# A change to a kernel

A Trainium2 kernel in Tile for eight cores. Each change is traced through the code before it is run; then its result is given, and at the end why.

## The inputs

From the reference program:

~~~python
D_MODEL = 1024
BATCH = 1
SEQ = 512
DEPTH = 1
D_MIX = D_MODEL
MOBA_HEADS = 8
MOBA_HEAD_DIM = 64
D_MOBA = MOBA_HEADS * MOBA_HEAD_DIM
GMLP_GROUPS = 8
GMLP_GROUP_DIM = 64
D_GMLP = GMLP_GROUPS * GMLP_GROUP_DIM
D_IN_PROJ = 3 * D_MOBA + 2 * D_GMLP
MOBA_BLOCK = 256
MOBA_TOPK = 3
Q_CHUNK = 128
GMLP_CHUNK = 128
NUM_BUCKETS = 32
REL_MAX_DISTANCE = 128
D_FF = -(-(8 * D_MODEL) // (3 * 256)) * 256
EPS = 1e-6
NEG = -1e9
kernel_name = 'hybrid_moba_chunked_gmlp_block'
_drawn_inputs = setup_float32
def setup_float32(seed: int = 0) -> dict:
    key = jax.random.key(0)
    ks = jax.random.split(key, 16)
    def nrm(k, shape, scale):
        return jax.random.normal(k, shape, jnp.float32) * scale
    return {
        'x': nrm(ks[0], (BATCH, SEQ, D_MODEL), 1.0),
        'rel_bias': nrm(ks[1], (NUM_BUCKETS, MOBA_HEADS), 0.3),
        'norm_mix': 1.0 + nrm(ks[2], (DEPTH, D_MODEL), 0.05),
        'w_in': nrm(ks[3], (DEPTH, D_MODEL, D_IN_PROJ), D_MODEL ** -0.5),
        'gmlp_ln_g': 1.0 + nrm(ks[4], (DEPTH, D_GMLP), 0.05),
        'gmlp_ln_b': nrm(ks[5], (DEPTH, D_GMLP), 0.02),
        'w_spatial': nrm(ks[6], (DEPTH, GMLP_GROUPS, GMLP_CHUNK, GMLP_CHUNK), GMLP_CHUNK ** -0.5),
        'b_spatial': 1.0 + nrm(ks[7], (DEPTH, GMLP_GROUPS, GMLP_CHUNK), 0.1),
        'out_norm_b': 1.0 + nrm(ks[8], (DEPTH, D_MOBA), 0.05),
        'out_norm_a': 1.0 + nrm(ks[9], (DEPTH, D_GMLP), 0.05),
        'w_out': nrm(ks[10], (DEPTH, D_MIX, D_MODEL), D_MIX ** -0.5),
        'norm_ffn': 1.0 + nrm(ks[11], (DEPTH, D_MODEL), 0.05),
        'w_gate': nrm(ks[12], (DEPTH, D_MODEL, D_FF), D_MODEL ** -0.5),
        'w_up': nrm(ks[13], (DEPTH, D_MODEL, D_FF), D_MODEL ** -0.5),
        'w_down': nrm(ks[14], (DEPTH, D_FF, D_MODEL), D_FF ** -0.5),
        'norm_final': 1.0 + nrm(ks[15], (D_MODEL,), 0.05),
    }
def setup_float32(seed=0):
    import zlib
    import numpy as np
    out = dict(_drawn_inputs(seed))
    spreads = {}
    factors = {'gmlp_ln_g': 3.917, 'gmlp_ln_b': 21.745}
    for name, (base, spread) in spreads.items():
        noise = np.random.default_rng([zlib.crc32(name.encode()), seed]).standard_normal(out[name].shape)
        drawn = base * np.exp(spread * noise) if base else spread * noise
        out[name] = __import__('jax').numpy.asarray(drawn.astype(out[name].dtype))
    for name, factor in factors.items():
        out[name] = (out[name] * factor).astype(out[name].dtype)
    return out
def setup_inputs():
    return {k: jnp.asarray(v).astype(jnp.bfloat16) for k, v in setup_float32(0).items()}
~~~

## The kernel

This version passes the check below.

~~~python
import math
from contextlib import ExitStack
import ml_dtypes
import numpy as np
import concourse.bass as bass
from concourse import mybir
from concourse.kernels.custom_comms.mesh import (
    tile_mesh_allgather_device,
    tile_mesh_alltoall_device,
)
ALU = mybir.AluOpType
ACT = mybir.ActivationFunctionType
AX = mybir.AxisListType
BF = mybir.dt.bfloat16
F32 = mybir.dt.float32
GROUPS = [list(range(8))]
ALL = ("core_a", "core_b", "hbm")
EPS = 1e-6
NEG = -1e9
def input_shard_spec():
    return {
        "rel_bias": (None, ALL),
        "gmlp_ln_g": (None, ALL),
        "gmlp_ln_b": (None, ALL),
        "w_spatial": (None, ALL, None, None),
        "b_spatial": (None, ALL, None),
        "w_gate": (None, None, ALL),
        "w_up": (None, None, ALL),
        "w_down": (None, ALL, None),
    }
def bucket_onehot():
    w = np.arange(640)
    dist = 511 - w
    n = np.maximum(dist, 0)
    nf = np.maximum(n, 16).astype(np.float32)
    large = 16 + (
        np.log(nf / np.float32(16)) / np.float32(math.log(128 / 16)) * np.float32(16)
    ).astype(np.int32)
    bucket = np.where(n < 16, n, np.minimum(large, 31))
    oh = np.zeros((33, 640), np.float32)
    oh[bucket, w] = 1.0
    oh[:, dist < 0] = 0.0
    oh[32, dist < 0] = NEG
    return oh.astype(ml_dtypes.bfloat16)
def const_bf16():
    c = np.zeros((128, 386), np.float32)
    p = np.arange(128)
    c[p, p] = 1.0
    c[p, 128 + 127 - p] = 1.0
    c[:, 256:384] = p[None, :] >= p[:, None]
    c[:64, 384] = 1.0 / 512
    c[64:, 385] = 1.0 / 512
    return c.astype(ml_dtypes.bfloat16)
def const_f32():
    p = np.arange(128)
    c = np.zeros((128, 160), np.float32)
    c[:, :128] = (p[:, None] % 32 == p[None, :] % 32) / 1024.0
    c[:, 128:] = (p[:, None] % 32 == np.arange(32)[None, :]) / 4.0
    return c
MT = [(0, 128), (128, 128), (256, 96)]
EXPSET = "exp_and_others"
def kernel(tc, ins, outs):
    nc = tc.nc
    out = outs[0]
    x = ins["x"][0]
    onehot_d = nc.inline_tensor(bucket_onehot(), name="bucket_onehot")
    cbf_d = nc.inline_tensor(const_bf16(), name="const_bf")
    cf_d = nc.inline_tensor(const_f32(), name="const_f")
    E = mybir.EngineType
    with ExitStack() as es:
        sb = es.enter_context(tc.sbuf_pool(name="sb", bufs=1))
        pp = es.enter_context(tc.psum_pool(name="pp", bufs=7))
        ps1 = es.enter_context(tc.psum_pool(name="ps1", bufs=1))
        es.enter_context(
            tc.manual_schedule(engines={E.PE, E.Activation, E.DVE, E.SP})
        )
        misc = ps1.tile([128, 512], F32, name="misc")
        def T(shape, dt, name):
            return sb.tile(shape, dt, name=name)
        def bank(name):
            return pp.tile([128, 512], F32, name=name, tag="bank")
        def small(name):
            return misc[:, 0:256]
        def mm(o, l, r, start=True, stop=True, **kw):
            nc.tensor.matmul(o, l, r, start=start, stop=stop, **kw)
        q2 = nc.scalar
        gq = nc.gpsimd
        xt = [T([128, 1024], BF, f"xt{i}") for i in range(4)]
        w_sb = T([128, 8, 320], BF, "w_sb")
        wv = ins["w_in"][0].rearrange("(k p) (c h j) -> p k c h j", p=128, c=5, h=8)
        def load_x(i):
            return (q2 if i < 2 else nc.sync).dma_start(out=xt[i][:], in_=x[128 * i : 128 * i + 128, :])
        load_x(0)
        cbf = T([128, 386], BF, "cbf")
        q2.dma_start(out=cbf[:, 0:128], in_=cbf_d[:, 0:128])
        load_x(1)
        nc.scalar.preload_act_table(ACT.Gelu_apprx_tanh)
        ident, anti, triu = cbf[:, 0:128], cbf[:, 128:256], cbf[:, 256:384]
        sel = cbf[:, 384:386]
        grows = T([8, 128], BF, "grows")
        gq.dma_start(out=grows[:], in_=ins["norm_mix"][0].rearrange("(k p) -> k p", p=128))
        tblc = T([33, 1], BF, "tblc")
        oh = T([33, 640], BF, "oh")
        gq.dma_start(out=tblc[0:32, :], in_=ins["rel_bias"][:, :])
        pid = nc.sync.partition_id()
        nc.sync.dma_start(out=oh[:], in_=onehot_d[:, :])
        def load_w(slot, c):
            nc.sync.dma_start(
                out=w_sb[:, :, 64 * slot : 64 * slot + 64],
                in_=wv[:, :, c, bass.ds(pid, 1), :].rearrange("p k o j -> p k (o j)"),
            )
        xr = [T([128, 256], BF, f"xr{h}") for h in range(2)]
        late = []
        DEPTH = 3
        def load_late(o, i):
            d = nc.sync.dma_start(out=o, in_=i)
            late.append(d.ins)
            if len(late) > DEPTH:
                tc.add_manual_dep(
                    d.ins, late[-1 - DEPTH].name,
                    mybir.DependencyInfo(mybir.DependencyClass.Sync, mybir.DependencyReason.DATA),
                    reason="bound the loads in flight",
                )
        rb = T([128, 5], BF, "rb")
        toep = T([128, 512], BF, "toep")
        dr = es.enter_context(tc.tile_pool(name="dr", bufs=1, space=bass.MemoryType.DRAM))
        rb_d = dr.tile([1, 640], BF, name="rb_d")
        def store_bias():
            nc.sync.dma_start(out=rb_d[:].rearrange("o (b p) -> p (o b)", p=128), in_=rb[:])
        def load_toep():
            src = rb_d[:]
            nc.sync.dma_start(out=toep[:], in_=bass.AP(src.tensor, src.offset, [[1, 128], [1, 512]]))
        growf = T([8, 128], BF, "growf")
        gfT = T([128, 8], F32, "gfT")
        gfin = T([128, 256], BF, "gfin")
        wo = T([128, 8, 1024], BF, "wo")
        wov = ins["w_out"][0].rearrange("(h r d) n -> h d r n", h=2, r=8)
        wg = T([128, 8, 352], BF, "wg")
        wu = T([128, 8, 352], BF, "wu")
        wd = T([128, 3, 1024], BF, "wd")
        def load_xr_piece(h, j):
            nc.sync.dma_start(
                out=xr[h][32 * j : 32 * j + 32, :],
                in_=x[bass.ds(pid * 32 + 256 * h, 32), 256 * j : 256 * j + 256],
            )
        def load_gain_piece(t, src, j):
            nc.sync.dma_start(
                out=t[32 * j : 32 * j + 32, :],
                in_=src[256 * j : 256 * j + 256].unsqueeze(0).broadcast_to([32, 256]),
            )
        def load_rest():
            wos = [
                (wo[64 * hh : 64 * hh + 64, r0 : r0 + 2, :], wov[hh, :, r0 : r0 + 2, :])
                for r0 in range(0, 8, 2)
                for hh in range(2)
            ]
            for n, (o, i) in enumerate(wos):
                load_late(o, i)
                load_small(1 if small_loads else 0)
                if n % 2:
                    load_xr_piece(0, n // 2)
            for k0 in range(0, 8, 4):
                for t, nm in ((wg, "w_gate"), (wu, "w_up")):
                    load_late(
                        t[:, k0 : k0 + 4, :],
                        ins[nm][0].rearrange("(k p) n -> p k n", p=128)[:, k0 : k0 + 4, :],
                    )
            for m, (o, sz) in enumerate(MT):
                load_late(wd[0:sz, m, :], ins["w_down"][0, o : o + sz, :])
                load_xr_piece(1, m)
            load_xr_piece(1, 3)
            for j in range(4):
                load_gain_piece(gfin, ins["norm_final"], j)
        wsp = T([128, 128], BF, "wsp")
        bsp = T([1, 128], BF, "bsp")
        lnb = T([1, 64], BF, "lnb")
        lng = T([128, 64], BF, "lng")
        growo = T([8, 128], BF, "growo")
        cf = T([128, 160], F32, "cf")
        pair, selt = cf[:, 0:128], cf[:, 128:160]
        small_loads = [
            (cbf[:, 128:386], cbf_d[:, 128:386]),
            (wsp[:], ins["w_spatial"][0, 0]),
            (cf[:], cf_d[:, :]),
        ]
        def load_small(n):
            for _ in range(n):
                o, i = small_loads.pop(0)
                nc.sync.dma_start(out=o, in_=i)
        for o, i in (
            (lnb[:], ins["gmlp_ln_b"][0:1, :]),
            (bsp[:], ins["b_spatial"][0]),
            (lng[:], ins["gmlp_ln_g"][0:1, :].broadcast_to([128, 64])),
            (growo[:, 0:64], ins["out_norm_b"][0].rearrange("(k p) -> k p", p=64)),
            (growo[:, 64:128], ins["out_norm_a"][0].rearrange("(k p) -> k p", p=64)),
            (growf[:], ins["norm_ffn"][0].rearrange("(k p) -> k p", p=128)),
        ):
            first = gq.dma_start(out=o, in_=i)
        for stream in ("s0", "s1", "y0", "y1", "h00", "h01", "h10", "h11", "z00", "z01", "z10", "z11", "o0", "o1"):
            tc.hold_ready_signals(GROUPS, first.ins, stream=stream)
        zero = T([128, 256], BF, "zero")
        nc.vector.memset(zero[:], 0.0)
        nhalf = T([128, 2], F32, "nhalf")
        nc.vector.memset(nhalf[:], -0.5)
        ones1 = T([1, 64], BF, "ones1")
        nc.vector.memset(ones1[:], 1.0)
        onec = T([128, 1], BF, "onec")
        nc.vector.memset(onec[:], 1.0)
        ones = T([128, 128], BF, "ones")
        nc.vector.memset(ones[:], 1.0)
        nc.vector.memset(tblc[32:33, :], 1.0)
        v_sb = T([128, 4, 64], BF, "v_sb")
        def warm(n):
            ps = bank("warm")
            for _ in range(n):
                mm(ps[0:1, 0:256], zero[:, 0:1], zero[:])
        def rsqrt_pool(name, src, n):
            t = T([128, n], F32, f"{name}_t")
            nc.vector.tensor_scalar(t[:], src, EPS, None, ALU.add)
            r = T([128, n], F32, f"{name}_r")
            nc.gpsimd.tensor_tensor(r[:], t[:], nhalf[:, 0:n], ALU.pow)
            return r
        kT = T([64, 512], BF, "kT")
        gT = T([128, 8], F32, "gT")
        goT = T([128, 8], F32, "goT")
        st = [
            {"ms": T([128, 2], F32, f"ms{h}")} for h in range(2)
        ]
        def rel_bias_mm():
            bps = st[0]["bps"] = bank("bias")
            for b in range(5):
                mm(bps[:, b : b + 1], oh[:, 128 * b : 128 * b + 128], tblc[:])
        def mix_gain_mm():
            mm(misc[:, 8:16], grows[:], ident[0:8, 0:8])
        def bias_gain_out():
            nc.vector.tensor_copy(rb[:], misc[:, 0:5])
            nc.vector.tensor_copy(gT[:], misc[:, 8:16])
        def sq_act(i):
            junk = T([128, 1024], BF, f"junka{i}")
            nc.scalar.activation(
                junk[:], xt[i][:], ACT.Square, scale=1.0 / 32, accum_out=st[i // 2]["ms"][:, i % 2 : i % 2 + 1]
            )
        def sq_dve(i):
            junk = T([128, 1024], BF, f"junkb{i}")
            nc.vector.scalar_tensor_tensor(
                junk[:], xt[i][:], 1.0 / 1024, xt[i][:],
                ALU.mult, ALU.mult, accum_out=st[i // 2]["ms"][:, i % 2 : i % 2 + 1],
            )
        def x_rstd(h):
            s = st[h]
            s["rs"] = T([128, 2], F32, f"rs{h}")
            me = s["me"] = T([128, 2], F32, f"me{h}")
            nc.vector.tensor_scalar(me[:], s["ms"][:], EPS, None, ALU.add)
            nc.gpsimd.tensor_tensor(s["rs"][:], me[:], nhalf[:], ALU.pow)
        def x_diag(h):
            s = st[h]
            s["dg"] = T([128, 2, 128], BF, f"dg{h}")
            for c in range(2):
                (nc.vector, nc.gpsimd)[h].tensor_scalar(
                    s["dg"][:, c, :], ident, s["rs"][:, c : c + 1], None, ALU.mult
                )
        def x_bcast(h):
            s = st[h]
            s["ps_rbc"] = bank(f"ps_rbc{h}")
            for c in range(2):
                mm(s["ps_rbc"][:, 128 * c : 128 * c + 128], ones[:], s["dg"][:, c, :])
        def x_bcast_out(h):
            s = st[h]
            s["rbc"] = T([128, 256], BF, f"rbc{h}")
            nc.scalar.copy(s["rbc"][:], s["ps_rbc"][:, 0:256])
        def transposes(h, c):
            if c == 0:
                st[h]["hT"] = T([128, 8, 256], BF, f"hT{h}")
            for kh in range(2):
                ps = st[h][f"ps_t{c}{kh}"] = bank(f"ps_t{h}{c}{kh}")
                for k in range(4):
                    kk = 4 * kh + k
                    mm(ps[:, 128 * k : 128 * k + 128], xt[2 * h + c][:, 128 * kk : 128 * kk + 128], ident)
        def transposes_out(h, c, kh, on_act):
            hT = st[h]["hT"]
            psv = st[h][f"ps_t{c}{kh}"][:].rearrange("p (k t) -> p k t", k=4)
            if on_act:
                for k in range(4):
                    kk = 4 * kh + k
                    nc.scalar.activation(
                        hT[:, kk, 128 * c : 128 * c + 128], psv[:, k, :], ACT.Copy, scale=gT[:, kk : kk + 1]
                    )
            else:
                nc.vector.tensor_tensor(
                    hT[:, 4 * kh : 4 * kh + 4, 128 * c : 128 * c + 128], psv,
                    gT[:, 4 * kh : 4 * kh + 4].unsqueeze(2).broadcast_to([128, 4, 128]), ALU.mult,
                )
        KO = (0, 1, 2, 3, 4, 5, 6, 7)
        def proj_tok(h, name, o):
            hT = st[h]["hT"]
            ps = bank(f"ps_{name}{h}")
            for c in range(2):
                for n, k in enumerate(KO):
                    mm(ps[:, 64 * c : 64 * c + 64], hT[:, k, 128 * c : 128 * c + 128], w_sb[:, k, o : o + 64],
                       n == 0, n == 7)
            st[h]["ps_" + name] = ps
        def proj_u(h):
            hT = st[h]["hT"]
            ps = bank(f"ps_u{h}")
            for n, k in enumerate(KO):
                mm(ps[64:128, 0:256], w_sb[:, k, 128:192], hT[:, k, :], n == 0, n == 7, tile_position=(0, 64))
            st[h]["ps_u"] = ps
        def proj_qk(h):
            hT = st[h]["hT"]
            ps = bank(f"ps_qk{h}")
            for n, k in enumerate(KO):
                mm(ps[:, 0:256], w_sb[:, k, 0:128], hT[:, k, :], n == 0, n == 7)
            st[h]["ps_qk"] = ps
        def ln_stats(h):
            s = st[h]
            gz2 = T([128, 2, 64], F32, f"gz2{h}")
            for c in range(2):
                nc.vector.scalar_tensor_tensor(
                    gz2[:, c, :], s["gz"][:, c, :], 1.0 / 512, s["gz"][:, c, :], ALU.mult, ALU.mult,
                    accum_out=s["stt"][:, 2 + c : 3 + c],
                )
            sta = s["sta"] = T([128, 8, 4], F32, f"lnsta{h}")
            tile_mesh_allgather_device(
                tc, sta[:], s["stt"][:], "R p f -> S p R f", replica_groups=GROUPS, stream=f"s{h}"
            )
        def z_out(h):
            s = st[h]
            s["gz"] = T([128, 2, 64], F32, f"gz{h}")
            s["stt"] = T([128, 4], F32, f"lnst{h}")
            for c in range(2):
                nc.scalar.activation(
                    s["gz"][:, c, :], s["ps_z"][:, 64 * c : 64 * c + 64], ACT.Gelu_apprx_tanh,
                    scale=s["rs"][:, c : c + 1], accum_out=s["stt"][:, c : c + 1],
                )
        def u_scale(h):
            s = st[h]
            s["us"] = T([128, 256], F32, f"us{h}")
            nc.vector.tensor_tensor(
                s["us"][64:128, :], s["ps_u"][64:128, 0:256], s["rbc"][64:128, :], ALU.mult
            )
        def u_out(h):
            s = st[h]
            s["uT"] = T([128, 256], BF, f"uT{h}")
            nc.scalar.activation(s["uT"][64:128, :], s["us"][64:128, :], ACT.Gelu_apprx_tanh)
        GC = math.sqrt(2 / math.pi)
        GQ = math.sqrt(0.044715)
        class gelu_tanh_z:
            def __init__(self, h):
                self.s = st[h]
                self.x = self.s["ps_z"][:, 0:128]
                self.t = T([128, 128], F32, f"gezt{h}")
                self.k = T([128, 4], F32, f"gezk{h}")
                s = self.s
                s["gz"] = T([128, 2, 64], F32, f"gz{h}")
                s["stt"] = T([128, 4], F32, f"lnst{h}")
                s["eps"] = T([128, 2], F32, f"lneps{h}")
            def scales(self):
                s = self.s
                nc.vector.tensor_scalar(self.k[:, 0:2], s["rs"][:], GQ, None, ALU.mult)
                nc.vector.tensor_scalar(self.k[:, 2:4], s["rs"][:], GC, None, ALU.mult)
                nc.vector.tensor_scalar(s["eps"][:], s["me"][:], 4 * EPS, None, ALU.mult)
            def a(self):
                for c in range(2):
                    o = slice(64 * c, 64 * c + 64)
                    nc.scalar.activation(self.t[:, o], self.x[:, o], ACT.Square, scale=self.k[:, c : c + 1])
            def b(self):
                nc.vector.scalar_tensor_tensor(self.t[:], self.t[:], 1.0, self.x, ALU.add, ALU.mult)
            def c(self):
                for c in range(2):
                    o = slice(64 * c, 64 * c + 64)
                    nc.scalar.activation(self.t[:, o], self.t[:, o], ACT.Tanh, scale=self.k[:, 2 + c : 3 + c])
            def d(self):
                s = self.s
                for c in range(2):
                    o = slice(64 * c, 64 * c + 64)
                    nc.vector.scalar_tensor_tensor(
                        s["gz"][:, c, :], self.t[:, o], 1.0, self.x[:, o], ALU.add, ALU.mult,
                        accum_out=s["stt"][:, c : c + 1],
                    )
        class gelu_tanh_u:
            def __init__(self, h):
                self.s = st[h]
                self.x = self.s["us"][64:128, :]
                self.t = T([128, 256], F32, f"geut{h}")
            def a(self):
                nc.scalar.activation(self.t[64:128, :], self.x, ACT.Square, scale=GQ)
            def b(self):
                t = self.t[64:128, :]
                nc.vector.scalar_tensor_tensor(t, t, 1.0, self.x, ALU.add, ALU.mult)
            def c(self):
                t = self.t[64:128, :]
                nc.scalar.activation(t, t, ACT.Tanh, scale=GC)
            def d(self):
                u = self.s["uT"] = T([128, 256], F32, "uT1")
                nc.vector.scalar_tensor_tensor(u[64:128, :], self.t[64:128, :], 1.0, self.x, ALU.add, ALU.mult)
        def qk_out(h):
            s = st[h]
            qT = s["qT"] = T([64, 256], BF, f"qT{h}")
            nc.vector.scalar_tensor_tensor(
                qT[:], s["ps_qk"][0:64, 0:256], 0.125, s["rbc"][0:64, :], ALU.mult, ALU.mult
            )
            nc.vector.tensor_tensor(
                kT[:, 256 * h : 256 * h + 256], s["ps_qk"][64:128, 0:256], s["rbc"][64:128, :], ALU.mult
            )
        def v_out(h):
            s = st[h]
            for c in range(2):
                o, i, r = v_sb[:, 2 * h + c, :], s["ps_v"][:, 64 * c : 64 * c + 64], s["rs"][:, c : c + 1]
                if h == 0:
                    nc.vector.tensor_scalar(o, i, r, None, ALU.mult)
                else:
                    nc.scalar.activation(o, i, ACT.Copy, scale=r)
        def scores(h, c):
            s = st[h]
            i = 2 * h + c
            n = 128 * (i + 1)
            ps = bank(f"ps_s{i}")[:, 0:n]
            mm(ps, anti, toep[:, 512 - n : 512], True, False)
            mm(ps, s["qT"][:, 128 * c : 128 * c + 128], kT[:, 0:n], False, True)
            s[f"ps_s{c}"] = ps
        def softmax(h, c):
            s = st[h]
            i = 2 * h + c
            n = 128 * (i + 1)
            nm = T([128, 1], F32, f"nm{i}")
            nc.vector.tensor_reduce(nm[:], s[f"ps_s{c}"], AX.X, ALU.max, negate=True)
            P = T([128, n], BF, f"P{i}")
            sm = T([128, 1], F32, f"sm{i}")
            nc.scalar.activation(P[:], s[f"ps_s{c}"], ACT.Exp, bias=nm[:], accum_out=sm[:])
            s[f"P{c}"], s[f"sm{c}"] = P, sm
        def p_diag(h, c):
            s = st[h]
            i = 2 * h + c
            rs = T([128, 1], F32, f"rsm{i}")
            nc.vector.reciprocal(rs[:], s[f"sm{c}"][:])
            dg = T([128, 128], BF, f"dgp{i}")
            nc.vector.tensor_scalar(dg[:], ident, rs[:], None, ALU.mult)
            s[f"dgp{c}"] = dg
        def p_trans(h, c):
            s = st[h]
            i = 2 * h + c
            n = 128 * (i + 1)
            ps_p = bank(f"ps_p{i}")[:, 0:n]
            for b in range(i + 1):
                mm(ps_p[:, 128 * b : 128 * b + 128], s[f"P{c}"][:, 128 * b : 128 * b + 128], s[f"dgp{c}"][:])
            s[f"ps_p{c}"] = ps_p
        def p_out(h, c, copy):
            n = 128 * (2 * h + c + 1)
            st[h][f"PT{c}"] = T([128, n], BF, f"PT{2 * h + c}")
            copy(st[h][f"PT{c}"][:], st[h][f"ps_p{c}"])
        def pv(h, c):
            s = st[h]
            i = 2 * h + c
            if c == 0:
                s["ps_y"] = bank(f"ps_y{h}")
            for b in range(i + 1):
                mm(s["ps_y"][0:64, 128 * c : 128 * c + 128], v_sb[:, b, :],
                   s[f"PT{c}"][:, 128 * b : 128 * b + 128], b == 0, b == i)
        def y_out(h, copy):
            s = st[h]
            yv = s["ysend"][:].rearrange("p s t -> p (s t)")
            copy(yv[0:64, :], s["ps_y"][0:64, 0:256])
        def gmlp_center(h):
            s = st[h]
            mv = T([128, 4], F32, f"mv{h}")
            nc.vector.tensor_reduce(mv[:], s["sta"][:].rearrange("p r f -> p f r"), AX.X, ALU.add)
            m2 = T([128, 2], F32, f"m2{h}")
            nc.vector.scalar_tensor_tensor(
                m2[:], mv[:, 0:2], 1.0 / (512 * 512), mv[:, 0:2], ALU.mult, ALU.mult
            )
            mu = T([128, 2], F32, f"mu{h}")
            nc.vector.tensor_scalar(mu[:], mv[:, 0:2], 1.0 / 512, None, ALU.mult)
            var = T([128, 2], F32, f"var{h}")
            for c in range(2):
                nc.vector.scalar_tensor_tensor(
                    var[:, c : c + 1], mv[:, 2 + c : 3 + c], m2[:, c : c + 1], m2[:, c : c + 1],
                    ALU.max, ALU.subtract,
                )
            s.update(mu=mu, var=var)
        def gmlp_rstd(h):
            s = st[h]
            if h == 0:
                s["rstd"] = rsqrt_pool("rstd0", s["var"][:], 2)
            else:
                nc.vector.tensor_tensor(s["var"][:], s["var"][:], s["eps"][:], ALU.add)
                s["rstd"] = T([128, 2], F32, "rstd1")
                nc.gpsimd.tensor_tensor(s["rstd"][:], s["var"][:], nhalf[:], ALU.pow)
        def gmlp_zb(h):
            s = st[h]
            mu = s["mu"]
            zb = T([128, 2, 64], BF, f"zb{h}")
            for c in range(2):
                nc.vector.scalar_tensor_tensor(
                    zb[:, c, :], s["gz"][:, c, :], mu[:, c : c + 1], lng[:], ALU.subtract, ALU.mult
                )
            s["zb"] = zb
        def gmlp_scale(h):
            s = st[h]
            s["wr"] = T([128, 2, 128], BF, f"wr{h}")
            for c in range(2):
                nc.vector.tensor_scalar(s["wr"][:, c, :], wspT[:], s["rstd"][:, c : c + 1], None, ALU.mult)
        def gmlp_mix(h):
            s = st[h]
            s["ysend"] = T([128, 8, 32], BF, f"ysend{h}")
            for c in range(2):
                o = misc[64:128, 256 + 128 * c : 384 + 128 * c]
                mm(o, lnb[:], rsum[:], True, False, tile_position=(0, 64))
                mm(o, ones1[:], bsp[:], False, False, tile_position=(0, 64))
                mm(o, s["zb"][:, c, :], s["wr"][:, c, :], False, True, tile_position=(0, 64))
        def gmlp_out(h):
            s = st[h]
            yv = s["ysend"][:].rearrange("p s t -> p (s t)")
            if h == 0:
                nc.vector.tensor_tensor(yv[64:128, :], s["uT"][64:128, :], misc[64:128, 256:512], ALU.mult)
            else:
                nc.vector.scalar_tensor_tensor(
                    yv[64:128, :], s["uT"][64:128, :], 0.5, misc[64:128, 256:512], ALU.mult, ALU.mult
                )
        def send_y(h):
            s = st[h]
            Y = T([128, 8, 32], BF, f"Y{h}")
            tile_mesh_alltoall_device(tc, Y[:], s["ysend"][:], replica_groups=GROUPS, stream=f"y{h}")
            s["Y"] = Y
        def outproj_in(h):
            s = st[h]
            Y = s["Y"]
            Yg = T([128, 8, 32], BF, f"Yg{h}")
            nc.vector.tensor_tensor(
                Yg[:], Y[:], goT[:].unsqueeze(2).broadcast_to([128, 8, 32]), ALU.mult
            )
            sq = T([128, 8, 32], BF, f"sq{h}")
            nc.scalar.activation(sq[:], Y[:], ACT.Square)
            s.update(Yg=Yg, sq=sq)
        def outproj_norm(h):
            for r in range(8):
                for j in range(4):
                    mm(misc[32 * j : 32 * j + 32, 0:2], st[h]["sq"][:, r, :], sel, r == 0, r == 7,
                       tile_position=(0, 32 * j))
        def outproj_mm(h):
            s = st[h]
            s["psb"] = bank(f"psb{h}")
            s["psa"] = bank(f"psa{h}")
            for r in range(8):
                for j in range(4):
                    for hh, ps in ((0, s["psb"]), (1, s["psa"])):
                        mm(
                            ps[32 * j : 32 * j + 32, 0:256], s["Yg"][64 * hh : 64 * hh + 64, r, :],
                            wo[64 * hh : 64 * hh + 64, r, 256 * j : 256 * j + 256],
                            r == 0, r == 7, tile_position=(64 * hh, 32 * j),
                        )
        def x1_rab(h):
            s = st[h]
            s["rab"] = rsqrt_pool(f"rab{h}", misc[:, 0:2], 2)
        def x1_a(h):
            s = st[h]
            rab = s["rab"]
            t = T([128, 256], F32, f"x1t{h}")
            nc.vector.scalar_tensor_tensor(t[:], s["psb"][:, 0:256], rab[:, 0:1], xr[h][:], ALU.mult, ALU.add)
            x1b = T([128, 256], BF, f"x1b{h}")
            nc.vector.scalar_tensor_tensor(x1b[:], s["psa"][:, 0:256], rab[:, 1:2], t[:], ALU.mult, ALU.add)
            junk = T([128, 256], BF, f"junkx{h}")
            s1 = T([128, 1], F32, f"s1{h}")
            nc.scalar.activation(junk[:], x1b[:], ACT.Square, accum_out=s1[:])
            s.update(x1t=t, x1b=x1b, s1=s1)
        def x1_full(h):
            s = st[h]
            x1 = T([128, 256], F32, f"x1{h}")
            nc.vector.scalar_tensor_tensor(
                x1[:], s["psa"][:, 0:256], s["rab"][:, 1:2], s["x1t"][:], ALU.mult, ALU.add
            )
            s["x1"] = x1
        def x1_stat(h):
            s = st[h]
            mm(misc[:, 8:9], pair, s["s1"][:])
            s["r2"] = rsqrt_pool(f"r2{h}", misc[:, 8:9], 1)
        def x1_spread(h):
            s = st[h]
            s["ps_r2"] = bank(f"ps_r2{h}")
            mm(s["ps_r2"][:, 0:32], s["r2"][:].broadcast_to([128, 128]), selt)
        def x1_diag(h):
            s = st[h]
            s["dgx"] = T([128, 128], BF, f"dgx{h}")
            nc.vector.tensor_scalar(s["dgx"][:], ident, s["r2"][:], None, ALU.mult)
        def x1_trans(h):
            s = st[h]
            s["ps_h"] = bank(f"ps_h{h}")
            for c in range(2):
                mm(s["ps_h"][:, 128 * c : 128 * c + 128], s["x1b"][:, 128 * c : 128 * c + 128],
                   ident if h == 0 else s["dgx"][:])
        def h2_gain(h):
            s = st[h]
            s["h2"] = [T([128, 4, 32], BF, f"h2{h}{g}") for g in range(2)]
            if h == 0:
                s["hg"] = [T([128, 4, 32], BF, f"hg{h}{g}") for g in range(2)]
            for g in range(2):
                o = (s["hg"] if h == 0 else s["h2"])[g]
                nc.vector.tensor_tensor(
                    o[:].rearrange("p (j c) t -> p c j t", c=2),
                    s["ps_h"][:, 0:256].rearrange("p (c j t) -> p c j t", c=2, j=4)[:, :, 2 * g : 2 * g + 2, :],
                    gfT[:].rearrange("p (j c) -> p c j", c=2)[:, :, 2 * g : 2 * g + 2]
                    .unsqueeze(3).broadcast_to([128, 2, 2, 32]),
                    ALU.mult,
                )
        def h2_out(h):
            s = st[h]
            s["H2"] = []
            for g in range(2):
                h2 = s["h2"][g]
                if h == 0:
                    nc.vector.tensor_tensor(
                        h2[:], s["hg"][g][:], s["ps_r2"][:, 0:32].unsqueeze(1).broadcast_to([128, 4, 32]), ALU.mult
                    )
                H2 = T([128, 8, 128], BF, f"H2{h}{g}")
                tile_mesh_allgather_device(
                    tc, H2[:], h2[:].rearrange("p k t -> p (k t)"), "R p f -> S p R f",
                    replica_groups=GROUPS, stream=f"h{h}{g}",
                )
                s["H2"].append(H2[:].rearrange("p r (k t) -> p k r t", k=4))
        def gu_mm(h, m, gi):
            s = st[h]
            o, sz = MT[m]
            if gi == 0:
                s["ps_gu"] = bank(f"ps_gu{h}{m}")
            for k in range(8):
                mm(s["ps_gu"][0:sz, 256 * gi : 256 * gi + 256], (wg, wu)[gi][:, k, o : o + sz], s["H2"][k // 4][:, k % 4],
                   k == 0, k == 7)
        def gu_out(h, m):
            s = st[h]
            o, sz = MT[m]
            if m == 0:
                s["f"] = T([128, 3, 256], BF, f"f{h}")
            a = T([128, 256], F32, f"a{h}{m}")
            nc.scalar.activation(a[0:sz, :], s["ps_gu"][0:sz, 0:256], ACT.Silu)
            nc.vector.tensor_tensor(s["f"][0:sz, m, :], a[0:sz, :], s["ps_gu"][0:sz, 256:512], ALU.mult)
        def gate_up(h, m):
            gu_mm(h, m, 0)
            gu_mm(h, m, 1)
            gu_out(h, m)
        def down(h, half):
            s = st[h]
            zs = T([128, 8, 4, 32], BF, f"zs{h}{half}")
            for d2 in range(2):
                ps = bank(f"ps_d{h}{half}{d2}")
                for dd in range(2):
                    dt = 4 * half + 2 * d2 + dd
                    for m, (o, sz) in enumerate(MT):
                        mm(ps[:, 256 * dd : 256 * dd + 256], wd[0:sz, m, 128 * dt : 128 * dt + 128],
                           s["f"][0:sz, m, :], m == 0, m == 2)
                src = ps[:].rearrange("p (d s t) -> p d s t", d=2, s=8)
                dst = zs[:, :, 2 * d2 : 2 * d2 + 2, :].rearrange("p s d t -> p d s t")
                if d2 == 0:
                    nc.scalar.copy(dst, src)
                else:
                    nc.vector.tensor_copy(dst, src)
            Z = T([128, 8, 128], BF, f"Z{h}{half}")
            tile_mesh_alltoall_device(
                tc, Z[:], zs[:].rearrange("p s d t -> p s (d t)"), replica_groups=GROUPS,
                stream=f"z{h}{half}",
            )
            s[f"Z{half}"] = Z
        def sum_z(h, half):
            s = st[h]
            if half == 0:
                s["ps_x"] = bank(f"ps_x{h}")
            Z = s[f"Z{half}"]
            for c in range(2):
                for r in range(8):
                    for jj in range(2):
                        j = 2 * half + jj
                        dl = 2 * jj + c
                        mm(
                            s["ps_x"][32 * j : 32 * j + 32, 128 * c : 128 * c + 128],
                            Z[:, r, 32 * dl : 32 * dl + 32], ident,
                            r == 0, r == 7, tile_position=(0, 32 * j),
                        )
        def final(h):
            s = st[h]
            x2 = T([128, 256], F32, f"x2{h}")
            nc.vector.tensor_tensor(x2[:], s["ps_x"][:, 0:256], s["x1"][:], ALU.add)
            junk = T([128, 256], BF, f"junkf{h}")
            s2 = T([128, 1], F32, f"s2{h}")
            nc.scalar.activation(junk[:], x2[:], ACT.Square, accum_out=s2[:])
            ps2 = small(f"ps_f{h}")
            mm(ps2[:, 0:1], pair, s2[:])
            r3 = rsqrt_pool(f"r3{h}", ps2[:, 0:1], 1)
            o = T([128, 256], BF, f"o{h}")
            nc.vector.scalar_tensor_tensor(o[:], x2[:], r3[:], gfin[:], ALU.mult, ALU.mult)
            O = T([128, 8, 256], BF, f"O{h}")
            tile_mesh_allgather_device(
                tc, O[:], o[:], "R p f -> S p R f", replica_groups=GROUPS, stream=f"o{h}"
            )
            ov = out[0, 256 * h : 256 * h + 256, :].rearrange("(r t) n -> t r n", r=8)
            for j in range(4):
                nc.sync.dma_start(
                    out=ov[:, :, 256 * j : 256 * j + 256], in_=O[32 * j : 32 * j + 32, :, :]
                )
        dcopy, acopy = nc.vector.tensor_copy, nc.scalar.copy
        load_w(4, 4)
        load_w(2, 3)
        load_w(0, 0)
        warm(13)
        mix_gain_mm()
        transposes(0, 0)
        rel_bias_mm()
        sq_act(0)
        nc.scalar.copy(rb[:], st[0]["bps"][:, 0:5])
        store_bias()
        load_x(2)
        load_w(1, 1)
        load_toep()
        load_w(3, 2)
        load_small(2)
        load_x(3)
        load_rest()
        nc.vector.tensor_copy(gT[:], misc[:, 8:16])
        transposes(0, 1)
        sq_act(1)
        transposes_out(0, 0, 0, False)
        transposes_out(0, 0, 1, False)
        transposes_out(0, 1, 0, False)
        x_rstd(0)
        transposes_out(0, 1, 1, False)
        warm(8)
        proj_tok(0, "z", 256)
        x_diag(0)
        z_out(0)
        x_bcast(0)
        x_bcast_out(0)
        ln_stats(0)
        proj_u(0)
        sq_act(2)
        u_scale(0)
        u_out(0)
        nc.scalar.preload_act_table_set(EXPSET)
        proj_qk(0)
        proj_tok(0, "v", 192)
        qk_out(0)
        wspT = T([128, 128], BF, "wspT")
        rsum = T([1, 128], BF, "rsum")
        gmlp_center(0)
        gmlp_rstd(0)
        scores(0, 0)
        scores(0, 1)
        mm(misc[:, 16:144], wsp[:], ident)
        softmax(0, 0)
        softmax(0, 1)
        nc.vector.tensor_tensor(wspT[:], misc[:, 16:144], triu, ALU.mult)
        mm(misc[0:1, 144:272], onec[:], wspT[:])
        mm(misc[:, 272:280], growo[:], ident[0:8, 0:8])
        mm(misc[:, 280:288], growf[:], ident[0:8, 0:8])
        transposes(1, 0)
        v_out(0)
        p_diag(0, 0)
        p_diag(0, 1)
        p_trans(0, 0)
        p_trans(0, 1)
        nc.vector.tensor_copy(rsum[:], misc[0:1, 144:272])
        nc.vector.tensor_copy(goT[:], misc[:, 272:280])
        nc.vector.tensor_copy(gfT[:], misc[:, 280:288])
        gmlp_zb(0)
        gmlp_scale(0)
        p_out(0, 0, acopy)
        p_out(0, 1, acopy)
        gmlp_mix(0)
        pv(0, 0)
        pv(0, 1)
        gmlp_out(0)
        y_out(0, acopy)
        send_y(0)
        transposes(1, 1)
        transposes_out(1, 0, 0, False)
        transposes_out(1, 0, 1, True)
        transposes_out(1, 1, 0, False)
        transposes_out(1, 1, 1, False)
        warm(3)
        proj_tok(1, "z", 256)
        outproj_in(0)
        outproj_norm(0)
        sq_act(3)
        x1_rab(0)
        outproj_mm(0)
        x_rstd(1)
        x_diag(1)
        proj_u(1)
        gz = gelu_tanh_z(1)
        gz.scales()
        x1_a(0)
        x1_trans(0)
        x1_stat(0)
        gz.a()
        h2_gain(0)
        gz.b()
        gz.c()
        x_bcast(1)
        x_bcast_out(1)
        proj_qk(1)
        x1_spread(0)
        h2_out(0)
        proj_tok(1, "v", 192)
        gz.d()
        ln_stats(1)
        qk_out(1)
        scores(1, 0)
        scores(1, 1)
        v_out(1)
        softmax(1, 0)
        softmax(1, 1)
        u_scale(1)
        gu = gelu_tanh_u(1)
        gu.a()
        gu.b()
        gu.c()
        p_diag(1, 0)
        p_diag(1, 1)
        nc.scalar.preload_act_table(ACT.Silu)
        gmlp_center(1)
        gmlp_rstd(1)
        gu.d()
        gmlp_zb(1)
        gmlp_scale(1)
        gu_mm(0, 0, 0)
        p_trans(1, 0)
        p_trans(1, 1)
        p_out(1, 0, dcopy)
        p_out(1, 1, acopy)
        gu_mm(0, 0, 1)
        gu_out(0, 0)
        pv(1, 0)
        pv(1, 1)
        gmlp_mix(1)
        y_out(1, acopy)
        gmlp_out(1)
        send_y(1)
        x1_full(0)
        gate_up(0, 1)
        gu_mm(0, 2, 0)
        outproj_in(1)
        outproj_norm(1)
        x1_rab(1)
        outproj_mm(1)
        gu_mm(0, 2, 1)
        x1_a(1)
        gu_out(0, 2)
        x1_stat(1)
        x1_diag(1)
        x1_full(1)
        down(0, 0)
        x1_trans(1)
        h2_gain(1)
        h2_out(1)
        down(0, 1)
        for m in range(3):
            gate_up(1, m)
        sum_z(0, 0)
        sum_z(0, 1)
        final(0)
        down(1, 0)
        down(1, 1)
        sum_z(1, 0)
        sum_z(1, 1)
        final(1)
~~~

## The check

Each version is built for the chip and then run in the instruction-level simulator with its race detector on. The run must end, and the outputs must be finite and agree with the reference within bounds. A version can fail by a data race, a semaphore race, a deadlock, NaN or inf, wrong values, a read of memory that it has not written, or a refusal by the build. The simulator fills memory that was never written with NaN and refuses most reads of bytes that still belong to an earlier tile. Tile gives a tile its slot at its first write; tiles of one tag take their slots in the order in which the code first writes them, while other ready work may be reordered; a deadlock over slots is found when the kernel is built. The race detector takes semaphore waits and drains, with what follows from them, as order. Queue order serves between TensorE's matmuls and transposes, except in the row-tile case below; on another engine it does not order a compute instruction's write after an earlier compute instruction's read, whatever the distance. It also counts as data races, when nothing orders them, two engines on one PSUM bank and 32-partition quadrant, reads included; two matmuls from different row tiles of one tiling mode into one bank and quadrant; and two Pool instructions in which different Q7 cores both read or both write the same 16 partitions, the cores being counted from each operand's start partition. A wait on an engine's compute instruction covers its earlier compute instructions. Most reads of SBUF or PSUM bytes last written under another tensor's name are refused, padding included.

## Change 1, to the kernel above

~~~diff
--- before.py
+++ after.py
@@ -196,12 +196,14 @@
             (growf[:], ins["norm_ffn"][0].rearrange("(k p) -> k p", p=128)),
         ):
             first = gq.dma_start(out=o, in_=i)
-        for stream in ("s0", "s1", "y0", "y1", "h00", "h01", "h10", "h11", "z00", "z01", "z10", "z11", "o0", "o1"):
+        for stream in ("s0", "s1", "y0", "y1", "h00", "h01", "h10", "h11", "z00", "z01", "z10", "z11", "o00", "o01", "o10", "o11"):
             tc.hold_ready_signals(GROUPS, first.ins, stream=stream)
         zero = T([128, 256], BF, "zero")
         nc.vector.memset(zero[:], 0.0)
         nhalf = T([128, 2], F32, "nhalf")
         nc.vector.memset(nhalf[:], -0.5)
+        epst = T([128, 1], F32, "epst")
+        nc.vector.memset(epst[:], EPS)
         ones1 = T([1, 64], BF, "ones1")
         nc.vector.memset(ones1[:], 1.0)
         onec = T([128, 1], BF, "onec")
@@ -636,64 +638,75 @@
             gu_mm(h, m, 0)
             gu_mm(h, m, 1)
             gu_out(h, m)
-        def down(h, half):
-            s = st[h]
-            zs = T([128, 8, 4, 32], BF, f"zs{h}{half}")
-            for d2 in range(2):
-                ps = bank(f"ps_d{h}{half}{d2}")
-                for dd in range(2):
-                    dt = 4 * half + 2 * d2 + dd
+        def down(h, c, fine=False):
+            s = st[h]
+            zs = T([128, 8, 4, 32], BF, f"zs{h}{c}")
+            per = 1 if fine else 2
+            for n in range(4 // per):
+                ps = bank(f"ps_d{h}{c}{n}")
+                for d in range(per):
+                    dt = 2 * (n * per + d) + c
                     for m, (o, sz) in enumerate(MT):
-                        mm(ps[:, 256 * dd : 256 * dd + 256], wd[0:sz, m, 128 * dt : 128 * dt + 128],
+                        mm(ps[:, 256 * d : 256 * d + 256], wd[0:sz, m, 128 * dt : 128 * dt + 128],
                            s["f"][0:sz, m, :], m == 0, m == 2)
-                src = ps[:].rearrange("p (d s t) -> p d s t", d=2, s=8)
-                dst = zs[:, :, 2 * d2 : 2 * d2 + 2, :].rearrange("p s d t -> p d s t")
-                if d2 == 0:
-                    nc.scalar.copy(dst, src)
-                else:
-                    nc.vector.tensor_copy(dst, src)
-            Z = T([128, 8, 128], BF, f"Z{h}{half}")
+                (nc.scalar.copy if n % 2 == 0 else nc.vector.tensor_copy)(
+                    zs[:, :, n * per : n * per + per, :].rearrange("p s d t -> p d s t"),
+                    ps[:, 0 : 256 * per].rearrange("p (d s t) -> p d s t", d=per, s=8),
+                )
+            Z = T([128, 8, 128], BF, f"Z{h}{c}")
             tile_mesh_alltoall_device(
                 tc, Z[:], zs[:].rearrange("p s d t -> p s (d t)"), replica_groups=GROUPS,
-                stream=f"z{h}{half}",
-            )
-            s[f"Z{half}"] = Z
-        def sum_z(h, half):
-            s = st[h]
-            if half == 0:
-                s["ps_x"] = bank(f"ps_x{h}")
-            Z = s[f"Z{half}"]
-            for c in range(2):
-                for r in range(8):
-                    for jj in range(2):
-                        j = 2 * half + jj
-                        dl = 2 * jj + c
-                        mm(
-                            s["ps_x"][32 * j : 32 * j + 32, 128 * c : 128 * c + 128],
-                            Z[:, r, 32 * dl : 32 * dl + 32], ident,
-                            r == 0, r == 7, tile_position=(0, 32 * j),
-                        )
-        def final(h):
-            s = st[h]
-            x2 = T([128, 256], F32, f"x2{h}")
-            nc.vector.tensor_tensor(x2[:], s["ps_x"][:, 0:256], s["x1"][:], ALU.add)
-            junk = T([128, 256], BF, f"junkf{h}")
-            s2 = T([128, 1], F32, f"s2{h}")
-            nc.scalar.activation(junk[:], x2[:], ACT.Square, accum_out=s2[:])
-            ps2 = small(f"ps_f{h}")
-            mm(ps2[:, 0:1], pair, s2[:])
-            r3 = rsqrt_pool(f"r3{h}", ps2[:, 0:1], 1)
+                stream=f"z{h}{c}",
+            )
+            s[f"Z{c}"] = Z
+        def sum_z(h, c):
+            s = st[h]
+            ps = s[f"ps_x{c}"] = bank(f"ps_x{h}{c}")
+            Z = s[f"Z{c}"]
+            for r in range(8):
+                for j in range(4):
+                    mm(ps[32 * j : 32 * j + 32, 0:128], Z[:, r, 32 * j : 32 * j + 32], ident,
+                       r == 0, r == 7, tile_position=(0, 32 * j))
+        def final_x(h, c):
+            s = st[h]
+            if c == 0:
+                s["x2"] = T([128, 256], F32, f"x2{h}")
+                s["s2"] = T([128, 2], F32, f"s2{h}")
+                s["junk2"] = T([128, 256], BF, f"junkf{h}")
+                s["xg"] = T([128, 256], F32, f"xg{h}")
+            o = slice(128 * c, 128 * c + 128)
+            nc.vector.tensor_tensor(s["x2"][:, o], s[f"ps_x{c}"][:, 0:128], s["x1"][:, o], ALU.add)
+            nc.scalar.activation(
+                s["junk2"][:, o], s["x2"][:, o], ACT.Square, accum_out=s["s2"][:, c : c + 1]
+            )
+            nc.vector.tensor_tensor(s["xg"][:, o], s["x2"][:, o], gfin[:, o], ALU.mult)
+        def final_stat(h):
+            s = st[h]
+            ps = bank(f"ps_f{h}")
+            for c in range(2):
+                mm(ps[:, 0:1], pair, s["s2"][:, c : c + 1], c == 0, c == 1)
+            s["ps_f"] = ps
+            if h == 0:
+                s["r3"] = rsqrt_pool(f"r3{h}", ps[:, 0:1], 1)
+            else:
+                s["r3"] = T([128, 1], F32, f"r3{h}")
+                nc.scalar.activation(s["r3"][:], ps[:, 0:1], ACT.Abs_reciprocal_sqrt, bias=epst[:])
+        def final_out(h):
+            s = st[h]
             o = T([128, 256], BF, f"o{h}")
-            nc.vector.scalar_tensor_tensor(o[:], x2[:], r3[:], gfin[:], ALU.mult, ALU.mult)
+            nc.scalar.activation(o[:, 0:128], s["xg"][:, 0:128], ACT.Copy, scale=s["r3"][:])
+            nc.vector.tensor_scalar(o[:, 128:256], s["xg"][:, 128:256], s["r3"][:], None, ALU.mult)
             O = T([128, 8, 256], BF, f"O{h}")
-            tile_mesh_allgather_device(
-                tc, O[:], o[:], "R p f -> S p R f", replica_groups=GROUPS, stream=f"o{h}"
-            )
             ov = out[0, 256 * h : 256 * h + 256, :].rearrange("(r t) n -> t r n", r=8)
-            for j in range(4):
-                nc.sync.dma_start(
-                    out=ov[:, :, 256 * j : 256 * j + 256], in_=O[32 * j : 32 * j + 32, :, :]
-                )
+            for g in range(2):
+                p = slice(64 * g, 64 * g + 64)
+                tile_mesh_allgather_device(
+                    tc, O[p], o[p], "R p f -> S p R f", replica_groups=GROUPS, stream=f"o{h}{g}"
+                )
+                for j in (2 * g, 2 * g + 1):
+                    nc.sync.dma_start(
+                        out=ov[:, :, 256 * j : 256 * j + 256], in_=O[32 * j : 32 * j + 32, :, :]
+                    )
         dcopy, acopy = nc.vector.tensor_copy, nc.scalar.copy
         load_w(4, 4)
         load_w(2, 3)
@@ -705,8 +718,8 @@
         sq_act(0)
         nc.scalar.copy(rb[:], st[0]["bps"][:, 0:5])
         store_bias()
+        load_w(1, 1)
         load_x(2)
-        load_w(1, 1)
         load_toep()
         load_w(3, 2)
         load_small(2)
@@ -728,7 +741,6 @@
         x_bcast_out(0)
         ln_stats(0)
         proj_u(0)
-        sq_act(2)
         u_scale(0)
         u_out(0)
         nc.scalar.preload_act_table_set(EXPSET)
@@ -738,27 +750,27 @@
         wspT = T([128, 128], BF, "wspT")
         rsum = T([1, 128], BF, "rsum")
         gmlp_center(0)
-        gmlp_rstd(0)
         scores(0, 0)
         scores(0, 1)
         mm(misc[:, 16:144], wsp[:], ident)
         softmax(0, 0)
         softmax(0, 1)
+        gmlp_rstd(0)
         nc.vector.tensor_tensor(wspT[:], misc[:, 16:144], triu, ALU.mult)
         mm(misc[0:1, 144:272], onec[:], wspT[:])
         mm(misc[:, 272:280], growo[:], ident[0:8, 0:8])
         mm(misc[:, 280:288], growf[:], ident[0:8, 0:8])
-        transposes(1, 0)
-        v_out(0)
         p_diag(0, 0)
+        gmlp_zb(0)
         p_diag(0, 1)
         p_trans(0, 0)
+        transposes(1, 0)
         p_trans(0, 1)
         nc.vector.tensor_copy(rsum[:], misc[0:1, 144:272])
+        gmlp_scale(0)
+        v_out(0)
         nc.vector.tensor_copy(goT[:], misc[:, 272:280])
         nc.vector.tensor_copy(gfT[:], misc[:, 280:288])
-        gmlp_zb(0)
-        gmlp_scale(0)
         p_out(0, 0, acopy)
         p_out(0, 1, acopy)
         gmlp_mix(0)
@@ -767,6 +779,7 @@
         gmlp_out(0)
         y_out(0, acopy)
         send_y(0)
+        sq_act(2)
         transposes(1, 1)
         transposes_out(1, 0, 0, False)
         transposes_out(1, 0, 1, True)
@@ -782,9 +795,9 @@
         x_rstd(1)
         x_diag(1)
         proj_u(1)
+        x1_a(0)
         gz = gelu_tanh_z(1)
         gz.scales()
-        x1_a(0)
         x1_trans(0)
         x1_stat(0)
         gz.a()
@@ -804,35 +817,37 @@
         scores(1, 1)
         v_out(1)
         softmax(1, 0)
+        u_scale(1)
         softmax(1, 1)
-        u_scale(1)
         gu = gelu_tanh_u(1)
         gu.a()
+        p_diag(1, 0)
+        gmlp_center(1)
+        gmlp_rstd(1)
+        p_diag(1, 1)
         gu.b()
         gu.c()
-        p_diag(1, 0)
-        p_diag(1, 1)
         nc.scalar.preload_act_table(ACT.Silu)
-        gmlp_center(1)
-        gmlp_rstd(1)
-        gu.d()
         gmlp_zb(1)
         gmlp_scale(1)
         gu_mm(0, 0, 0)
         p_trans(1, 0)
+        gu_mm(0, 0, 1)
         p_trans(1, 1)
         p_out(1, 0, dcopy)
         p_out(1, 1, acopy)
-        gu_mm(0, 0, 1)
-        gu_out(0, 0)
+        gu.d()
+        gu_mm(0, 1, 0)
+        gmlp_mix(1)
         pv(1, 0)
         pv(1, 1)
-        gmlp_mix(1)
+        gmlp_out(1)
         y_out(1, acopy)
-        gmlp_out(1)
         send_y(1)
+        gu_out(0, 0)
         x1_full(0)
-        gate_up(0, 1)
+        gu_mm(0, 1, 1)
+        gu_out(0, 1)
         gu_mm(0, 2, 0)
         outproj_in(1)
         outproj_norm(1)
@@ -849,13 +864,21 @@
         h2_gain(1)
         h2_out(1)
         down(0, 1)
-        for m in range(3):
-            gate_up(1, m)
+        gate_up(1, 0)
         sum_z(0, 0)
+        final_x(0, 0)
+        gate_up(1, 1)
         sum_z(0, 1)
-        final(0)
+        final_x(0, 1)
+        gate_up(1, 2)
+        nc.scalar.preload_act_table(ACT.Abs_reciprocal_sqrt)
+        final_stat(0)
         down(1, 0)
-        down(1, 1)
+        final_out(0)
+        down(1, 1, True)
         sum_z(1, 0)
+        final_x(1, 0)
         sum_z(1, 1)
-        final(1)
+        final_x(1, 1)
+        final_stat(1)
+        final_out(1)
~~~

### Trace

1. The hunks, in order.
- Stream names: "o0", "o1" become "o00", "o01", "o10", "o11". A new `epst` [128,1] F32 is memset to EPS.
- `down(h, c, fine)` now takes output tiles dt = 2·j + c, in 2 or 4 banks. `sum_z` gets its own bank per c. `final` splits into `final_x`, `final_stat`, `final_out`. `r3` for h=1 comes from an ACT `Abs_reciprocal_sqrt`. The output gather is cut into two 64-partition halves.
- `load_w(1, 1)` goes before `load_x(2)`.
- `sq_act(2)` moves to after `send_y(0)`.
- In the h=0 attention part, `gmlp_rstd(0)`, `gmlp_zb(0)`, `gmlp_scale(0)`, `v_out(0)`, `transposes(1, 0)` move.
- `x1_a(0)` moves ahead of `gelu_tanh_z(1)`.
- In the h=1 part, `u_scale(1)`, `p_diag(1, ·)`, `gmlp_center/rstd(1)`, `gu.d()`, `gmlp_mix(1)`, `gmlp_out(1)` move. `gate_up(0, 1)` is taken apart: `gu_mm(0, 1, 0)` comes early, and `gu_out(0, 0)` comes after `send_y(1)`.
- The tail interleaves `gate_up(1, m)` with `sum_z`/`final_x` of h=0 and adds an activation table preload.

2. Streams. The gather uses `stream=f"o{h}{g}"`, with h, g in 0..1: o00, o01, o10, o11. All four are in the held list. Whether the mesh helper accepts `O[p]` with p = 64:128 lies in code left out.

3. `down` and `sum_z` layout. Coarse: n=0, d=0 gives dt=c in slot 0; n=1, d=1 gives dt=6+c in slot 3. Fine: n=0..3 gives dt=2n+c in slot n. The slot is j, and `sum_z` reads `Z[:, r, 32 * j : 32 * j + 32]` into rows 32j, columns for c. The old indices were dt = 4·half + dl, dl = 2jj + c, which is 2j + c as well. `x2[:, o]` takes columns 128c..128c+127. The mapping agrees.

4. The tail's operands. `s2` has two columns, each written by its own `accum_out`; both are written before `final_stat`. `mm(ps[:, 0:1], pair, s["s2"][:, c : c + 1], c == 0, c == 1)` adds both in one group. `bias=epst[:]` is a [128,1] pointer written at the start. `o` is written in disjoint column halves by ACT and DVE, then gathered. `xg` is written in both halves before `final_out`. The Trainium skill's ScalarE page warns of accuracy for `Rsqrt` and `Reciprocal`; it does not speak of `Abs_reciprocal_sqrt`, so its precision stays open at a small risk. The last Silu, in `gate_up(1, 2)`, precedes the preload.

5. The h=0 moves. `gmlp_rstd(0)` reads `var` from `gmlp_center(0)`, which is earlier. `gmlp_zb(0)` reads `mu`, `lng`, `gz`, all earlier. `gmlp_scale(0)` reads `wspT`, written by the DVE product before it, and `rstd`. `v_out(0)` still precedes `pv(0, 0)`. `rsum` is written before `gmlp_mix(0)`. `sq_act(2)` precedes `x_rstd(1)`. Each read has its writer above it.

6. Do the seven "bank" slots suffice here? After `scores(0, 1)`: v0, s0, s1 are live. The softmaxes release the last two. Then p0, t100, t101, p1 join v0: five. `v_out(0)` and `p_out` release three, then y0 makes three. In the h=1 projections: z1, psa0 (held until `x1_full(0)`), u1, rbc1, qk1, ps_r20 is six at the most, and rbc1's only reader is written before ps_r20. Later, v1, s2, s3 with psa0 and u1 make five. No deadlock follows.

7. The h=1 moves other than gate/up. `u_scale(1)` reads `ps_u` and `rbc`, both earlier. `gmlp_rstd(1)` reads `eps`, written by `gz.scales()`. `gu.d()` creates `uT` before `gmlp_out(1)`. `gmlp_mix(1)` creates `ysend` and fills misc rows 64..127, columns 256..511; between it and `gmlp_out(1)` only `pv` runs on PE, into a bank of its own. Nothing is lost.

8. The gate/up split. The function is unchanged: `if gi == 0: s["ps_gu"] = bank(f"ps_gu{h}{m}")`, with one key for all m. The new order is:
- `gu_mm(0, 0, 0)`: `s["ps_gu"]` = tile ps_gu00, columns 0..255 written.
- `gu_mm(0, 0, 1)`: ps_gu00, columns 256..511 written.
- `gu_mm(0, 1, 0)`: `s["ps_gu"]` = a new tile ps_gu01, columns 0..255 written.
- `gmlp_mix(1)`, `pv`, `gmlp_out(1)`, `y_out(1)`, `send_y(1)`: none touches the key.
- `gu_out(0, 0)`.
- `x1_full(0)`, then `gu_mm(0, 1, 1)`: ps_gu01, columns 256..511 written.

Which tile does `gu_out(0, 0)` read? Its lines use `s["ps_gu"][0:sz, 0:256]` and `s["ps_gu"][0:sz, 256:512]`, looked up when the call is made. By then the key names ps_gu01.

9. Followed through with o, sz = 0, 128. The ACT Silu reads ps_gu01 columns 0..255: those are the gate of m=1, written, but the wrong tile for m=0. The DVE product then reads ps_gu01 rows 0..127, columns 256..511. The only writer of those columns is `gu_mm(0, 1, 1)`, written later in the code, so the read precedes its write. Dependencies by access history order that matmul after the read, not before. With 7 slots and many earlier bank tiles, the slot has been used; those bytes belong to an earlier tile or were never written. Either way the read is refused or gives NaN. Tile ps_gu00 is never read, so m=0's gate and up are discarded.

10. Was the key changed elsewhere? The hunk at `down` shows `gate_up` and `gu_out(h, m)` only as context. No hunk touches `gu_mm` or `gu_out`. In the earlier program `gu_out(0, 0)` came before `gate_up(0, 1)`, so the single key held. The split of m=2 is sound: `gu_mm(0, 2, 0)` comes after `gu_out(0, 1)`, and nothing rebinds the key before `gu_out(0, 2)`.

11. Remaining banks. ps_gu00 has no reader and frees after PE is done with it. psb1, psa1, gu02, d-banks and h1 stay under seven. In the tail, `ps_x00` is read by `final_x(0, 0)` before `gate_up(1, 1)`; `ps_x01` likewise. The fine `down(1, 1, True)` uses four banks, each evacuated at once. No slot cycle is found that the build would report first.

12. Forecast. The certain fault is the rebound `s["ps_gu"]`: on every schedule, the DVE multiply of `gu_out(0, 0)` reads columns 256..511 of ps_gu01 before any write under that name. Wrong values in `f` would also follow, but the refused read comes first. The lesser risks are the half-partition gather and the activation function's accuracy, neither shown to fail. The forecast is a read of memory not written under its tile.

Verdict before the run: it reads memory that it has not written, or goes out of bounds (chance of passing: 3 in 100).

### Result

The version read memory that it had not written, or went out of bounds.

~~~text
concourse.bass_interp.WorkerFailure: Worker process crashed during simulation: 1 (exit code 1), 2 (exit code 1), 3 (exit code 1), 5 (exit code 1), 6 (exit code 1), 7 (exit code 1)
Worker 1 raised RuntimeError: Attempt to read data for psum tensor ps_gu01_827 (id: 38) accessed memory that's uninitialized
(The other workers' errors are in this exception's `raised`, and on stderr.)
~~~

## Trying a fix

Steps 8 and 9 found this fault. The message's PSUM tensor `ps_gu01` (827, id 38) is the tile that `gu_mm(0, 1, 0)` bound to the shared key; `gu_out(0, 0)` reads its unwritten up half. A key per m keeps the new order.

~~~diff
--- before.py
+++ after.py
@@ -623,7 +623,7 @@
             o, sz = MT[m]
             if gi == 0:
-                s["ps_gu"] = bank(f"ps_gu{h}{m}")
+                s[f"ps_gu{m}"] = bank(f"ps_gu{h}{m}")
             for k in range(8):
-                mm(s["ps_gu"][0:sz, 256 * gi : 256 * gi + 256], (wg, wu)[gi][:, k, o : o + sz], s["H2"][k // 4][:, k % 4],
+                mm(s[f"ps_gu{m}"][0:sz, 256 * gi : 256 * gi + 256], (wg, wu)[gi][:, k, o : o + sz], s["H2"][k // 4][:, k % 4],
                    k == 0, k == 7)
         def gu_out(h, m):
@@ -633,6 +633,6 @@
                 s["f"] = T([128, 3, 256], BF, f"f{h}")
             a = T([128, 256], F32, f"a{h}{m}")
-            nc.scalar.activation(a[0:sz, :], s["ps_gu"][0:sz, 0:256], ACT.Silu)
-            nc.vector.tensor_tensor(s["f"][0:sz, m, :], a[0:sz, :], s["ps_gu"][0:sz, 256:512], ALU.mult)
+            nc.scalar.activation(a[0:sz, :], s[f"ps_gu{m}"][0:sz, 0:256], ACT.Silu)
+            nc.vector.tensor_tensor(s["f"][0:sz, m, :], a[0:sz, :], s[f"ps_gu{m}"][0:sz, 256:512], ALU.mult)
         def gate_up(h, m):
             gu_mm(h, m, 0)
~~~

Each `gu_out` now reads the bank that both its `gu_mm` calls filled. `ps_gu00` lives longer: with psa0, p2, p3, `ps_gu01` and y1 that makes at most six of seven slots, and `gu_out(0, 0)` waits for nothing that needs a further slot. The remaining risk lies in what the early stop hid: the 64-partition gathers and the accuracy of `Abs_reciprocal_sqrt`. Both seem likely to hold. Chance of passing: 84 in 100.

The patched version passed the check.

The run confirms that with one key per m every read in `gu_out` finds a written bank, and that the build found no deadlock over slots; the patched version was not run on a chip. The count of six before the run is only an upper bound: `p_out(1, 0, dcopy)` and `p_out(1, 1, acopy)` read p2 and p3 before `gu_mm(0, 1, 0)` first writes `ps_gu01`, so in code order at most four banks are live there, psa0 and `ps_gu00` with p2 and p3, and then with `ps_gu01` and y1. The patch cures the fault: it adds no wait and gives up no part of the change. Both lines of `gu_mm` and both reads in `gu_out` are mended, and no other printed line uses the shared key.

## Why change 1 failed

The deciding rule is the check's: most reads of bytes not yet written under the tile's own name are refused, this one among them. Before the change, the order `gu_mm(0, 0, 1)`, `gu_out(0, 0)`, `gate_up(0, 1)` kept the single key pointing at the tile being consumed.

By the code a chip would be harmed too (not run): block m=0 of `f` would be built from the gate of m=1 and whatever the bank held, giving wrong values.

The trace in hindsight. Steps 8 and 9 decided it, and both hold.

The patched version settles the doubts on the half-partition gather in step 2 and the accuracy of `Abs_reciprocal_sqrt` in step 4, for this check.

To carry over. When a reordering starts one tile's production before an earlier tile's consumer is called, check that the consumer still gets the earlier tile, by a dictionary key distinct per tile or by a reference taken before the key is rebound, since a Python lookup takes the latest binding.
